# Hybrid layer: RWKV, dilated attention, convolution, gated merge and feed-forward

A Trainium2 kernel in raw Bass, and a series of changes to it. Each change is traced through the code, then its result is given.

Each engine runs its own instruction stream, and the streams are ordered only by semaphores, some of them wrapped in Signal with a fixed number of increments per pass. SP loads weight slots of KT * SC elements per partition into two w_raw buffers, ACT and Pool split each slot into w_hi and w_lo, and the PE multiplies with three matmuls per product into the eight PSUM banks of ps. The rwkv body runs NT passes, the first unrolled and the rest in a Fori loop, while the PE fills gaps with projection units that ACT evacuates from banks 6 and 7 and spills to DRAM. Later sections compute attention units, merge the branches under gates, and run the output and feed-forward projections. A Chain orders dependent instructions on one engine by waiting for each linked instruction.

## The inputs

The reference program's inputs, by name, type and shape:

~~~text
x: float32 [1, 512, 1024]
norm_mix_pre: float32 [1, 1024]
norm_mix_post: float32 [1, 1024]
norm_ffn_pre: float32 [1, 1024]
norm_ffn_post: float32 [1, 1024]
w_in: float32 [1, 1024, 8704]
rwkv_mu: float32 [1, 1792]
rwkv_w0: float32 [1, 512]
rwkv_w_up: float32 [1, 64, 512]
rwkv_a0: float32 [1, 512]
rwkv_a_up: float32 [1, 64, 512]
rwkv_g_up: float32 [1, 128, 512]
rwkv_k_k: float32 [1, 512]
rwkv_k_a: float32 [1, 512]
rwkv_r_k: float32 [1, 8, 64]
rwkv_ln_w: float32 [1, 512]
rwkv_ln_b: float32 [1, 512]
conv_w: float32 [1, 3, 512]
w_branch: float32 [1, 1280, 1024]
w_out: float32 [1, 1024, 1024]
w_ffn_in: float32 [1, 1024, 5632]
w_ffn_out: float32 [1, 2816, 1024]
~~~

## The kernel

This version passes the check below. Parts that the changes do not touch are left out, as marked.

~~~python
import math
from contextlib import ExitStack
import concourse.bass as bass
from concourse import mybir
def hybrid_layer(nc, x, norm_mix_pre, norm_mix_post, norm_ffn_pre, norm_ffn_post, w_in, rwkv_mu,
                 rwkv_w0, rwkv_w_up, rwkv_a0, rwkv_a_up, rwkv_g_up, rwkv_k_k, rwkv_k_a, rwkv_r_k,
                 rwkv_ln_w, rwkv_ln_b, conv_w, w_branch, w_out, w_ffn_in, w_ffn_out, out, spill):
    F = mybir.dt.float32
    R = mybir.dt.float32r
    I32 = mybir.dt.int32
    ALU = mybir.AluOpType
    ACT = mybir.ActivationFunctionType
    AX = mybir.AxisListType.X
    P = 128
    SEQ, D = x.shape[1], x.shape[2]
    NT = SEQ // P
    KT = D // P
    HD = 64
    NH = rwkv_r_k.shape[1]
    RW = NH * HD
    NJ = RW // P
    CW = conv_w.shape[2]
    CJ = CW // P
    HG, NG = 4, 3
    DILATION = (1, 4, 16)
    AJ = HG * NG * HD // P
    WINDOW = 128
    STRIDE = 4
    FT = w_ffn_out.shape[1] // P
    DFF = FT * P
    RT = rwkv_mu.shape[1] // P
    GATE0 = w_in.shape[2] - 3 * D
    PROJ_T = GATE0 // P
    CONV_T = 0
    ATT_T = RT + 3 * CJ
    SPILL_CONV, SPILL_ATT, SPILL_GATE = 0, 3 * CJ, PROJ_T - RT
    BT = 2 * NJ + 2
    NORM_EPS, GN_EPS = 1e-6, 64e-5
    DECAY = math.exp(-0.5)
    NEG = -3.0e38
    PAD = 2
    PITCH = SEQ + PAD
    LEVELS = 6
    SC = 256
    SLOT = KT * SC
    N_RWKV = RT * P // SC
    N_WIN = w_in.shape[2] // SC
    PER_T = 6
    S_REST = N_RWKV + NT * PER_T
    N_LEFT = N_WIN - S_REST
    N_MERGE, N_OUT, N_FIN, N_FOUT = D // SC, KT // 2, FT, FT // 2
    S_ATT = N_WIN
    S_MERGE = S_ATT + 1
    S_OUT = S_MERGE + N_MERGE
    S_FIN = S_OUT + N_OUT
    S_FOUT = S_FIN + N_FIN
    N_SLOTS = S_FOUT + N_FOUT
    C_MU = 0
    C_W0 = C_MU + RT
    C_A0 = C_W0 + NJ
    C_KK = C_A0 + NJ
    C_KA = C_KK + NJ
    C_RK = C_KA + NJ
    C_CONV = C_RK + NJ
    C_PRE = C_CONV + 3 * CJ
    C_FPRE = C_PRE + KT
    N_ROWS = C_FPRE + KT
    C_OMKA = 64
    S_X, S_Z, S_EPS = 0, 16, 60
    with ExitStack() as ctx:
        top = [(nc.sbuf_base + 63) // 64 * 64]
        def size(shape):
            return (4 * math.prod(shape[1:]) + 31) // 32 * 32
        def fixed(name, shape, dt=F):
            t = nc.alloc_sbuf_tensor_at(name, shape, dt, offset=top[0])
            top[0] += size(shape)
            return t
# ... lines 78 to 93 left out
        ARENA = top[0]
        def arena(name, shape, offset, dt=F):
            assert ARENA + offset + size(shape) <= nc.sbuf_usable_end, (name, offset)
            return nc.alloc_sbuf_tensor_at(name, shape, dt, offset=ARENA + offset), offset + size(shape)
        def up32(n):
            return (n + 31) // 32 * 32
# ... lines 100 to 103 left out
        AT_S = up32(RT * PITCH * 4)
        AT_C = up32((RT + CJ) * PITCH * 4)
        AT_Q = up32(ATT_T * PITCH * 4)
# ... lines 107 to 177 left out
        ps = ctx.enter_context(nc.psum_tensor("ps", [P, 8, SEQ], F))
        class Signal:
            def __init__(self, name, per=1):
                self.sem, self.per = ctx.enter_context(nc.semaphore(name)), per
            def at(self, turn=0, k=0):
                return turn * self.per + k + 1
        def sem(name):
            return ctx.enter_context(nc.semaphore(name))
# ... lines 186 to 204 left out
        sorted_ready, o_ready, stats_turned = sem("sorted_ready"), sem("o_ready"), sem("stats_turned")
        mix_max, mix_exp, mix_den, spread = sem("mix_max"), sem("mix_exp"), sem("mix_den"), sem("spread")
        y_c_ready = sem("y_c_ready")
        xm_ready, lora_ready, z_done, g_done = Signal("xm_ready"), Signal("lora_ready"), Signal("z_done"), Signal("g_done")
        z_ready, sig_ready, sums_run, exps_ready = Signal("z_ready"), Signal("sig_ready"), Signal("sums_run"), Signal("exps_ready")
        kk_ready, sq_ready, ssq_done, ssq_ready = Signal("kk_ready"), Signal("sq_ready"), Signal("ssq_done"), Signal("ssq_ready")
        norm_ready, ops_ready, g_ready = Signal("norm_ready"), Signal("ops_ready"), Signal("g_ready")
        toks_done, toks_ready, bonus_done = Signal("toks_done"), Signal("toks_ready"), Signal("bonus_done")
        mt_done, mt_ready = Signal("mt_done", NH), Signal("mt_ready", NH)
        q_done, q_ready = Signal("q_done", LEVELS - 1), Signal("q_ready", LEVELS)
        t_done, t_ready = Signal("t_done", LEVELS - 1), Signal("t_ready", LEVELS)
        tt_turned = Signal("tt_turned", LEVELS - 1)
        w_done, w_ready = Signal("w_done"), Signal("w_ready")
        x_done, x_ready = Signal("x_done", 2), Signal("x_ready", 2)
        u_done, u_ready = Signal("u_done", 2), Signal("u_ready", 2)
        s_done, s_ready = Signal("s_done", 2), Signal("s_ready", 2)
        y_done, y_mid, y_sq, y_var = Signal("y_done"), Signal("y_mid"), Signal("y_sq"), Signal("y_var")
        y_std, y_ready, y_turned, y_a_ready = Signal("y_std"), Signal("y_ready"), Signal("y_turned"), Signal("y_a_ready")
        state_zero = sem("state_zero")
        y_hi_ready, y_lo_ready = sem("y_hi_ready"), sem("y_lo_ready")
        att_tile_done = sem("att_tile_done")
        att_merged, pair_merged, merged_ready = sem("att_merged"), sem("pair_merged"), sem("merged_ready")
# ... lines 227 to 229 left out
        SPILLED = [16 * sum(1 for n in range(N_RWKV, N_WIN) if (n - N_RWKV) % 2 == b) for b in range(2)]
        block = ctx.enter_context(nc.Block())
        def cols(j0, n=1, lo=PAD, width=SEQ):
            return proj[:, j0:j0 + n, lo:lo + width]
        def q_row(gi, hh, which):
            rows, j = slice(HD * (hh % 2), HD * (hh % 2) + HD), hh // 2
            if gi == 0:
                return proj[rows, ATT_T + which * AJ + j, PAD:PAD + SEQ]
            return qk_sorted[rows, which, 2 * (gi - 1) + j]
        def sort_tokens(ap):
            return ap.rearrange("p (i r) -> p r i", r=STRIDE)
        def unsort(ap):
            return ap.rearrange("p (r i) -> p i r", r=STRIDE)
        def by_group(gi, ap):
            return ap if gi == 0 else unsort(ap)
        def token_blocks(ap):
            return ap.rearrange("p (i r) -> p i r", r=STRIDE)
        def over(ap, shape):
            return ap.unsqueeze(2).broadcast_to(shape)
        first_half = [lambda t, b=1 << l: t.rearrange("p h (n two b) -> p h n two b", two=2, b=b)[:, :, :, 0, :]
                      for l in range(LEVELS)]
        ATT_UNITS = [(gi, hh) for gi in range(NG) for hh in range(HG)]
        def blocks(gi):
            if gi == 0:
                return [(n, k) for n in range(NT) for k in range(max(0, n - 1), n + 1)]
            return [(r, r) for r in range(NT)]
        PART_ORDER = [*range(2 * NJ, BT), *range(2 * NJ)]
# ... lines 257 to 259 left out
        class Chain:
            def __init__(self, eng, s):
                self.eng, self.sem, self.base, self.k, self.per, self.turn = eng, s, 0, 0, 0, 0
            def link(self, ins):
                self.k += 1
                ins.then_inc(self.sem, 1)
                self.eng.wait_ge(self.sem, self.turn * self.per + self.base + self.k)
            def loop(self, per):
                self.base, self.k, self.per = self.base + self.k, 0, per
            def begin(self, turn):
                self.turn, self.k = turn, 0
            def end(self, turns):
                assert self.k == self.per, (self.k, self.per)
                self.base, self.k, self.per, self.turn = self.base + self.per * turns, 0, 0, 0
        def passes(eng, body, count):
            body(0)
            if count > 1:
                with eng.Fori(1, count, 1) as i:
                    body(i)
        @block.sync
        def _(sp):
# ... lines 281 to 285 left out
            def load(n, parts):
                b = par(n)
                if not (isinstance(n, int) and n < 2):
                    sp.wait_ge(lo_ready, n - 1)
                for dst, src in parts:
                    sp.dma_start(dst, src).then_inc(raw_loaded[b], 16)
            def par(n):
                return par.b
            half8 = lambda b: w_raw[:, b].rearrange("p (k c) -> p k c", k=KT)
            half2 = lambda b: w_raw[:, b].rearrange("p (k c) -> p k c", k=2)
            sp.dma_start(x_tok[:, 0:2], x[0].rearrange("(t p) d -> p t d", p=P)[:, 0:2]).then_inc(x_loaded[0], 16)
            par.b = 0
            load(0, [(half8(0), wi[0])])
            sp.dma_start(x_tok[:, 2:4], x[0].rearrange("(t p) d -> p t d", p=P)[:, 2:4]).then_inc(x_loaded[1], 16)
            par.b = 1
            load(1, [(half8(1), wi[1])])
            wi2 = w_in[0].rearrange("(k p) (n two c) -> n two p k c", p=P, c=SC, two=2)
            with sp.Fori(1, S_REST // 2 + 1, 1) as i:
                for b in range(2):
                    par.b = b
                    load(i * 2 + b, [(half8(b), wi2[i, b])])
            sd = spill.rearrange("t p s -> p t s")
            sp.wait_ge(xm_ready.sem, NT)
            for b in range(2):
                sp.wait_ge(spilled[b], 16 * (3 * CJ // 4))
            sp.dma_start(cols(CONV_T, 3 * CJ), sd[:, SPILL_CONV:SPILL_CONV + 3 * CJ]).then_inc(conv_loaded, 16)
            par.b = (S_REST + 1) % 2
            load(S_REST + 1, [(half8(par.b), wi[S_REST + 1])])
            sp.wait_ge(y_a_ready.sem, NT)
            for b in range(2):
                sp.wait_ge(spilled[b], 16 * (NT * PER_T // 2))
            sp.dma_start(cols(ATT_T, 3 * AJ), sd[:, SPILL_ATT:SPILL_ATT + 3 * AJ]).then_inc(qkv_loaded, 16)
            for n in range(S_REST + 2, N_WIN):
                par.b = n % 2
# ... lines 320 to 322 left out
            for g in range(N_MERGE):
                par.b = (S_MERGE + g) % 2
                load(S_MERGE + g, [(half8(par.b), wb[:, 0:2 * NJ, g * SC:(g + 1) * SC])])
                if g == 0:
                    for b in range(2):
                        sp.wait_ge(spilled[b], SPILLED[b])
                    sp.wait_ge(pv_done, len(ATT_UNITS))
                    gate = [sd[:, SPILL_GATE + br * KT:SPILL_GATE + (br + 1) * KT] for br in range(3)]
                    sp.dma_start(g_att[:], gate[2]).then_inc(g_att_loaded, 16)
                    sp.wait_ge(y_lo_ready, 2)
                if g >= 2:
                    sp.wait_ge(pair_merged, g - 1)
                for br in range(2):
                    sp.dma_start(g_ab[:, g % 2, br], gate[br][:, 2 * g:2 * g + 2]).then_inc(g_ab_loaded[g % 2], 16)
            for m in range(N_OUT):
                par.b = (S_OUT + m) % 2
                load(S_OUT + m, [(half2(par.b), wo[m])])
            sp.wait_ge(slot_used, S_OUT)
            sp.wait_ge(pair_merged, N_MERGE)
            sp.dma_start(x_in[:], x[0].rearrange("(t p) d -> p t d", p=P)).then_inc(xin_loaded, 16)
            sp.dma_start(gain_mix[:], norm_mix_post.broadcast_to((P, D))).then_inc(gains_loaded, 16)
            sp.dma_start(gain_ffn[:], norm_ffn_post.broadcast_to((P, D))).then_inc(gain_ffn_loaded, 16)
            wf2 = w_ffn_in[0].rearrange("(k p) (half n two c) -> n two half p k c", p=P, c=P, half=2, two=2)
            with sp.Fori(0, N_FIN // 2, 1) as i:
# ... lines 347 to 350 left out
            for m in range(N_FOUT):
                par.b = (S_FOUT + m) % 2
                load(S_FOUT + m, [(half2(par.b), wd[m])])
            sp.wait_ge(out_stored, 16 * NT)
        def raw_value(n, i=None, stride=2):
            extra = sum(1 for m in range(S_FIN, min(n + 1, S_FOUT)) if m % 2 == n % 2)
            value = 16 * (n // 2 + 1 + extra)
            if i is None:
                return value
            return i * (stride // 2 * (32 if n >= S_FIN else 16)) + value
# ... lines 361 to 392 left out
            def low(n, b):
                pool.wait_ge(hi_ready, n + 1)
                g.tensor_tensor(w_lo[:, b], w_raw[:, b], w_hi[:, b].bitcast(F), ALU.subtract).then_inc(lo_ready, 1)
# ... lines 396 to 409 left out
        def _(act):
# ... lines 411 to 413 left out
            def high(n, loaded, b):
                act.wait_ge(raw_loaded[b], loaded)
                if not (isinstance(n, int) and n < 2):
                    act.wait_ge(slot_used, n - 1)
                s.copy(w_hi[:, b], w_raw[:, b]).then_inc(hi_ready, 1)
            def root_mean_square(src, junk, c, done):
                link(s.activation(junk, src, ACT.Square, accum_out=stat[:, c:c + 1]))
                s.activation(stat[:, c:c + 1], stat[:, c:c + 1], ACT.Sqrt, bias=stat[:, S_EPS:S_EPS + 1],
                             scale=1.0 / D).then_inc(done, 1)
            def z_root_of(t, turn, slots):
                if t < NT - 1:
                    act.wait_ge(z_tile_done, turn * (NT - 1) + t + 1)
                else:
                    act.wait_ge(slot_used, slots)
                root_mean_square(ps[:, 2 * t:2 * t + 2].rearrange("p a b -> p (a b)"), squares[:], S_Z + t, z_root)
            def normed(turn, src, dst, f32, junk, ready, ahead):
                lag = 1 if turn else 0
                for i in range(NT + 2):
                    ahead(i)
                    j = i - lag
                    if 0 <= j < NT:
                        ready(j)
                        root_mean_square(src[:, j], junk, S_X + j, root_ready)
                        act.wait_ge(rstd_ready, turn * NT + j + 1)
                        s.activation(dst[:, j], src[:, j], ACT.Copy, scale=stat[:, S_X + j:S_X + j + 1]).then_inc(h_ready, 1)
                    if i >= 2:
                        c = slice((i - 2) * P, (i - 1) * P)
                        act.wait_ge(scaled, turn * NT + i - 1)
                        s.copy(a_hi[:, :, c], f32[:, :, c]).then_inc(a_hi_ready, 1)
            rows = [(rwkv_mu[0], RT, C_MU), (rwkv_w0[0], NJ, C_W0), (rwkv_a0[0], NJ, C_A0), (rwkv_k_k[0], NJ, C_KK),
                    (rwkv_k_a[0], NJ, C_KA), (norm_mix_pre[0], KT, C_PRE), (norm_ffn_pre[0], KT, C_FPRE)]
            for src, n, c in rows:
                act.dma_start(param_rows[c:c + n, :], src.rearrange("(a b) -> a b", b=P)).then_inc(rows_loaded, 16)
            act.dma_start(param_rows[C_RK:C_RK + NJ, :], rwkv_r_k[0].rearrange("(a b) c -> a (b c)", b=2)).then_inc(rows_loaded, 16)
            act.dma_start(param_rows[C_CONV:C_CONV + 3 * CJ, :],
                          conv_w[0].rearrange("k (a b) -> (k a) b", b=P)).then_inc(rows_loaded, 16)
            act.dma_start(lora_up[0:HD, :], rwkv_w_up[0]).then_inc(ups_loaded, 16)
            act.dma_start(lora_up[HD:P, :], rwkv_a_up[0]).then_inc(ups_loaded, 16)
# ... lines 452 to 456 left out
            act.wait_ge(params_ready, 1)
            act.dma_start(ln_wb[:, 0], rwkv_ln_w.broadcast_to((P, RW))).then_inc(ln_loaded, 16)
            act.dma_start(ln_wb[:, 1], rwkv_ln_b.broadcast_to((P, RW))).then_inc(ln_loaded, 16)
            for n in range(2, N_RWKV + 2):
                high(n, raw_value(n), n % 2)
            beside = spill[0:2 * NT * PER_T].rearrange("(i k two) p s -> i k p two s", k=PER_T, two=2)
            def rwkv(T):
                def need(sig_, k=0):
                    act.wait_ge(sig_.sem, sig_.at(T, k))
                def evacuate(q):
                    k, half = q // 2, q % 2
                    b = k % 2
                    if half == 0:
                        act.wait_ge(first_tile, T * PER_T + (k + 1))
                        if not (isinstance(T, int) and k < 2):
                            act.wait_ge(spilled[b], T * (8 * PER_T) + 16 * (k // 2))
                    else:
                        act.wait_ge(slot_used, T * PER_T + (N_RWKV + k + 1))
                    s.copy(spill_buf[:, b, half], ps[:, 6 + half]).then_inc(spill_copied, 1)
                    if half == 1:
                        act.wait_ge(spill_copied, T * (2 * PER_T) + (q + 1))
                        act.dma_start(beside[T, k], spill_buf[:, b]).then_inc(spilled[b], 16)
                        n = N_RWKV + k + 2
                        high(T * PER_T + n, raw_value(n, T, PER_T), n % 2)
# ... lines 481 to 488 left out
                need(g_done)
                s.copy(g_tok[:], ps[:, 2].rearrange("p (h c) -> p h c", h=NH)).then_inc(g_ready.sem, 1)
                evacuate(1)
                need(sums_run)
# ... lines 493 to 495 left out
                evacuate(2)
                need(ssq_ready)
                s.activation(sq[:], sq[:], ACT.Sqrt).then_inc(norm_ready.sem, 1)
                for q in (3, 4, 5):
                    evacuate(q)
                need(toks_done)
                s.copy(b_tok[:], ps[:, 4].rearrange("p (h c) -> p h c", h=NJ))
                s.copy(k_tok[:], ps[:, 5].rearrange("p (h c) -> p h c", h=NJ))
                s.copy(v_tok[:], ps[:, 0].rearrange("p (h c) -> p h c", h=NH)).then_inc(toks_ready.sem, 1)
                evacuate(6)
                evacuate(7)
                need(w_done)
                s.copy(wt[:], ps[:, 3:5].rearrange("p a (h t) -> p (a h) t", t=P)).then_inc(w_ready.sem, 1)
                for c in range(2):
                    r = slice(HD * c, HD * c + HD)
                    need(x_done, c)
                    s.copy(xs[r], ps[r, 4].rearrange("p (h v) -> p h v", h=NH)).then_inc(x_ready.sem, 1)
                    need(u_done, c)
                    s.copy(us[r], ps[r, 1].rearrange("p (h v) -> p h v", h=NH)).then_inc(u_ready.sem, 1)
                    if c == 0:
                        evacuate(8)
                need(y_mid)
# ... lines 518 to 524 left out
                dst = y_a[:].rearrange("p j (t c) -> p j t c", c=P)
                s.copy(dst[:, :, T], ps[:, 0].rearrange("p (j c) -> p j c", j=NJ)).then_inc(y_a_ready.sem, 1)
            act.wait_ge(state_zero, 1)
            passes(act, rwkv, NT)
            left = spill[2 * NT * PER_T:].rearrange("(n two) p s -> n p two s", two=2)
            def keep(m, bank):
                n, b = S_REST + m, (S_REST - N_RWKV + m) % 2
                act.wait_ge(slot_used, n + 1)
                act.wait_ge(spilled[b], 16 * ((n - N_RWKV) // 2))
                s.copy(spill_buf[:, b], ps[:, bank:bank + 2]).then_inc(spill_copied, 2)
                act.wait_ge(spill_copied, 2 * (n - N_RWKV) + 2)
                act.dma_start(left[m], spill_buf[:, b]).then_inc(spilled[b], 16)
                high(n + 2, raw_value(n + 2), n % 2)
# ... lines 538 to 540 left out
            for which in range(2):
                for j in range(4):
                    s.copy(qk_sorted[:, which, j].rearrange("p (r i) -> p r i", r=STRIDE),
                           sort_tokens(cols(ATT_T + which * AJ + 2 + j)[:, 0])).then_inc(sorted_ready, 1)
            n_units = len(ATT_UNITS)
            for u in range(n_units + 1):
# ... lines 547 to 557 left out
                if u > 0:
# ... lines 559 to 562 left out
                    if ATT_UNITS[w][0] == 0:
                        s.copy(pt_buf[:, w % 2], ps[:, 4:6].rearrange("p a b -> p (a b)")[:, 0:2 * SEQ - P]).then_inc(probs_t_ready, 1)
                    else:
                        s.copy(pt_buf[:, w % 2, 0:SEQ], ps[:, 4 + w % 2]).then_inc(probs_t_ready, 1)
            act.wait_ge(mix_max, 1)
            s.activation(weights[0:HG], weights[0:HG], ACT.Exp).then_inc(mix_exp, 1)
            keep(N_LEFT - 1, 6)
            def y_part(t):
                return y_a[:, t] if t < NJ else cols(CONV_T + t - NJ)[:, 0] if t < 2 * NJ else y_c[:, t - 2 * NJ]
            act.wait_ge(y_c_ready, 1)
            act.wait_ge(y_a_ready.sem, NT)
            for t in PART_ORDER:
                s.copy(y_hi[:, t], y_part(t)).then_inc(y_hi_ready, 1)
            high(S_ATT + 2, raw_value(S_ATT + 2), (S_ATT + 2) % 2)
            def gates(g):
                act.wait_ge(g_ab_loaded[g % 2], 32 * (g // 2 + 1))
                s.activation(g_ab[:, g % 2], g_ab[:, g % 2], ACT.Sigmoid).then_inc(g_ab_ready, 1)
# ... lines 580 to 583 left out
            for g in range(N_MERGE):
                high(S_MERGE + g + 2, raw_value(S_MERGE + g + 2), (S_MERGE + g) % 2)
                act.wait_ge(pair_merged, g + 1)
                s.copy(a_hi[:, 2 * g:2 * g + 2], merged[:, 2 * g:2 * g + 2]).then_inc(merged_ready, 1)
                if g + 2 < N_MERGE:
                    gates(g + 2)
# ... lines 590 to 616 left out
        def _(dve):
# ... lines 618 to 620 left out
            def recip_root(root, value, c, done=None):
                dve.wait_ge(root, value)
                last = v.reciprocal(stat[:, c:c + 1], stat[:, c:c + 1])
                link(last) if done is None else last.then_inc(done, 1)
            def add_normed(t, turn, xin, gain, dst, done):
                recip_root(z_root, turn * NT + t + 1, S_Z + t)
                link(v.scalar_tensor_tensor(out=row[:], in0=ps[:, 2 * t:2 * t + 2].rearrange("p a b -> p (a b)"),
                                            scalar=stat[:, S_Z + t:S_Z + t + 1], in1=gain[:], op0=ALU.mult, op1=ALU.mult))
                v.tensor_tensor(dst[:, t], xin[:, t], row[:], ALU.add).then_inc(done, 1)
                dve.wait_ge(done, t + 1)
# ... lines 631 to 662 left out
            def rwkv(T):
                def need(sig_, k=0):
                    dve.wait_ge(sig_.sem, sig_.at(T, k))
                r_, k_, v_ = xm[:, 0:NJ], xm[:, NJ:2 * NJ], xm[:, 2 * NJ:3 * NJ]
                four = (P, NJ, P)
                def par(c, n=NJ):
                    return over(params[:, c:c + n], (P, n, P))
# ... lines 670 to 706 left out
                need(ops_ready)
                link(v.tensor_copy(tt[:], ident[:].unsqueeze(1).broadcast_to((P, NH, P))))
                for h in range(NH):
                    need(mt_done, h)
                    v.tensor_tensor(mt[:, h].rearrange("p (a b) t -> p a b t", a=2),
                                    ps[:, 1 + h % 3].rearrange("p (a b t) -> p a b t", a=2, b=2),
                                    causal[:].unsqueeze(1).broadcast_to((P, 2, 2, P)), ALU.mult).then_inc(mt_ready.sem, 1)
                need(bonus_done)
                link(v.tensor_copy(small[:, 56:56 + NH], ps[:, 5, 0:NH]))
                need(mt_ready, NH - 1)
                link(v.transpose(wt[:], mt[:, :, 0]))
                for lv in range(LEVELS):
                    if lv == 0:
                        src = first_half[0](wt[:]).rearrange("p h n b -> p h (n b)")
                    else:
                        need(q_done, lv - 1)
                        src = ps[:, 0].rearrange("p (h c) -> p h c", h=NH)
                    v.tensor_tensor(qb[:], src, level_mask[:, lv].unsqueeze(1).broadcast_to((P, NH, HD)),
                                    ALU.mult).then_inc(q_ready.sem, 1)
                    dst = first_half[lv](tt[:])
                    if lv == 0:
                        need(q_ready, 0)
                        add = qb[:].rearrange("p h (n b) -> p h n b", b=1)
                    else:
                        need(t_done, lv - 1)
                        add = ps[:, 1].rearrange("p (h n b) -> p h n b", h=NH, b=1 << lv)
                    hn = "p h n b -> p (h n) b"
                    v.tensor_tensor(dst.rearrange(hn), dst.rearrange(hn), add.rearrange(hn), ALU.add).then_inc(t_ready.sem, 1)
                    if lv < LEVELS - 1:
                        need(t_ready, lv)
                        v.transpose(wt[:], tt[:]).then_inc(tt_turned.sem, 1)
                for c in range(2):
                    need(s_done, c)
                    link(v.tensor_tensor(state[:], state[:], ps[:, 2].rearrange("p (j h v) -> p j h v", j=NJ, h=2), ALU.add))
                    st = state[:].rearrange("p j h v -> p (j h) v")
                    v.tensor_tensor(st, st, over(small[:, 64 + 8 * c:72 + 8 * c], (P, NH, HD)), ALU.mult).then_inc(s_ready.sem, 1)
                need(y_done)
                y_ps = ps[:, 5].rearrange("p (h v) -> p h v", h=NH)
                full = (P, NH, HD)
                link(v.tensor_reduce(small[:, 40:40 + NH], y_ps, AX, ALU.add))
# ... lines 747 to 753 left out
                link(v.reciprocal(small[:, 48:48 + NH], small[:, 48:48 + NH]))
                link(v.tensor_tensor(y1[:], y1[:], over(small[:, 48:48 + NH], full), ALU.mult))
                lnw = [ln_wb[:, k].rearrange("p (h v) -> p h v", h=NH) for k in range(2)]
                link(v.tensor_tensor(y1[:], y1[:], lnw[0], ALU.mult))
                link(v.tensor_tensor(y1[:], y1[:], lnw[1], ALU.add))
                link(v.tensor_tensor(y1[:], y1[:], y2[:], ALU.add))
                need(g_ready)
                v.tensor_tensor(y1[:], y1[:], g_tok[:], ALU.mult).then_inc(y_ready.sem, 1)
                need(y_ready)
            ch.loop(25)
            def rwkv_pass(T):
                ch.begin(T)
                rwkv(T)
            passes(dve, rwkv_pass, NT)
            ch.end(NT)
            dve.wait_ge(dist_ready, 1)
            dve.wait_ge(y_a_ready.sem, NT)
            link(v.tensor_copy(dist_f[:], dist_i[:]))
            link(v.tensor_scalar(rem_i[:], dist_i[:], DILATION[2] // STRIDE - 1, None, ALU.bitwise_and))
# ... lines 773 to 798 left out
                for t in range(CJ):
                    tap = params[:, C_CONV + k * CJ + t:C_CONV + k * CJ + t + 1]
                    last = v.scalar_tensor_tensor(out=cols(X0 + t)[:, 0], in0=proj[:, C0 + t, k:k + SEQ], scalar=tap,
                                                  in1=cols(X0 + t)[:, 0], op0=ALU.mult, op1=ALU.add)
                link(last)
            link(v.tensor_tensor(cols(B0, CJ), cols(B0, CJ), cols(X0, CJ), ALU.mult))
            for t in range(AJ):
                dve.wait_ge(v_turned, t + 1)
                v.tensor_copy(cols(ATT_T + 2 * AJ + t)[:, 0], ps[:, t]).then_inc(v_ready, 1)
            dve.wait_ge(sorted_ready, 8)
            def keep_output(p):
                dve.wait_ge(pv_done, 2 * p + 2)
                gi, j = p // 2, p % 2
                if gi == 0:
                    v.tensor_copy(o_win[:, j], ps[:, 6 + p % 2]).then_inc(o_ready, 1)
                else:
                    v.tensor_copy(token_blocks(o_dil[:, gi - 1, j]), unsort(ps[:, 6 + p % 2])).then_inc(o_ready, 1)
            for u, (gi, hh) in enumerate(ATT_UNITS):
                dve.wait_ge(scores_done, u + 1)
                if u >= 2:
                    dve.wait_ge(probs_turned, u - 1)
                sb = 2 * (u % 2)
# ... lines 821 to 849 left out
                last = v.tensor_tensor(f(weights[row4, gi]), by_group(gi, ps[row4, gi]), f(top4), ALU.subtract)
            last.then_inc(mix_max, 1)
            dve.wait_ge(mix_exp, 1)
            link(v.tensor_tensor(den[row4, 0], weights[row4, 0], ps[row4, NG], ALU.mult))
            for gi in range(1, NG):
                link(v.tensor_tensor(token_blocks(den[row4, 1]), token_blocks(weights[row4, gi]), unsort(ps[row4, NG + gi]), ALU.mult))
                link(v.tensor_tensor(den[row4, 0], den[row4, 0], den[row4, 1], ALU.add))
            v.reciprocal(den[row4, 1], den[row4, 0]).then_inc(mix_den, 1)
            for j in range(2):
                dve.wait_ge(spread, 1 if j == 0 else 2)
                term = top_row[:]
                link(v.tensor_tensor(y_c[:, j], o_win[:, j], ps[:, NG * j], ALU.mult))
                for gi in range(1, NG):
                    link(v.tensor_tensor(term, o_dil[:, gi - 1, j], ps[:, NG * j + gi], ALU.mult))
                    link(v.tensor_tensor(y_c[:, j], y_c[:, j], term, ALU.add))
                if j == 0:
                    dve.wait_ge(spread, 2)
                last = v.tensor_tensor(y_c[:, j], y_c[:, j], ps[:, 6 + j], ALU.mult)
            last.then_inc(y_c_ready, 1)
            dve.wait_ge(y_c_ready, 1)
            def y_part(t):
                return y_a[:, t] if t < NJ else cols(CONV_T + t - NJ)[:, 0] if t < 2 * NJ else y_c[:, t - 2 * NJ]
# ... lines 872 to 920 left out
        def _(pe):
            t_ = nc.tensor
            def three(dst, w0, w1, a0, a1, first, last):
                t_.matmul(dst, w0, a0, start=first, stop=False)
                t_.matmul(dst, w0, a1, start=False, stop=False)
                return t_.matmul(dst, w1, a0, start=False, stop=last)
            def by_channel(b, bank, ahi, alo, col_tiles=2):
                wh = w_hi[:, b].rearrange("p (k c) -> p k c", k=KT)
                wl = w_lo[:, b].rearrange("p (k c) -> p k c", k=KT)
                for m in range(col_tiles):
                    c = slice(m * P, (m + 1) * P)
                    for k in range(KT):
                        last = three(ps[:, bank + m], wh[:, k, c], wl[:, k, c], ahi[:, k], alo[:, k], k == 0, k == KT - 1)
                return last
# ... lines 935 to 950 left out
            t_.transpose(ps[:, 7, 0:N_ROWS], param_rows[0:N_ROWS, :], ident[0:N_ROWS, 0:N_ROWS]).then_inc(rows_turned, 1)
            def turn_rows(src, turn):
                for t in range(NT):
                    pe.wait_ge(h_ready, turn * NT + t + 1)
                    for k in range(KT):
                        last = t_.transpose(ps[:, 2 * t + k // 4, k % 4 * P:(k % 4 + 1) * P], src[:, t, k * P:(k + 1) * P], ident[:])
                    last.then_inc(turned, 1)
# ... lines 958 to 961 left out
            def proj_pair(i):
                for b in range(2):
                    n = i * 2 + b
                    pe.wait_ge(lo_ready, n + 1)
                    if not isinstance(i, int):
                        pe.wait_ge(proj_out, n - 1)
                    by_channel(b, 2 * b, a_hi, a_lo).then_inc(slot_used, 1)
# ... lines 969 to 976 left out
            def rwkv(T):
                def need(sig_, k=0):
                    pe.wait_ge(sig_.sem, sig_.at(T, k))
                def heads(t, h):
                    r = slice(HD * (h % 2), HD * (h % 2) + HD)
                    return t[r, h // 2]
                units = iter(range(2 * PER_T * KT))
                def fill(count):
                    for _ in range(count):
                        u = next(units)
                        q, kt = u // KT, u % KT
                        k, half = q // 2, q % 2
                        b = (N_RWKV + k) % 2
                        if u % (2 * KT) == 0:
                            pe.wait_ge(lo_ready, T * PER_T + (N_RWKV + k + 1))
                        if kt == 0 and not (isinstance(T, int) and q < 2):
                            pe.wait_ge(spill_copied, T * (2 * PER_T) + (q - 1))
                        wh = w_hi[:, b].rearrange("p (k c) -> p k c", k=KT)
                        wl = w_lo[:, b].rearrange("p (k c) -> p k c", k=KT)
                        c = slice(half * P, (half + 1) * P)
                        last = three(ps[:, 6 + half], wh[:, kt, c], wl[:, kt, c], a_hi[:, kt], a_lo[:, kt], kt == 0, kt == KT - 1)
                        if kt == KT - 1:
                            last.then_inc(slot_used if half else first_tile, 1)
# ... lines 1000 to 1007 left out
                last.then_inc(z_done.sem, 1)
                t_.matmul(ps[:, 2], xm[:, RT - 1], g_up[:], start=True, stop=True).then_inc(g_done.sem, 1)
                fill(2)
                need(sq_ready)
                t_.matmul(ps[:, 3], head_ones[:], sq[:].rearrange("p j t -> p (j t)"), start=True, stop=True).then_inc(ssq_done.sem, 1)
                fill(34)
                need(ops_ready)
# ... lines 1015 to 1018 left out
                for h in range(NH):
# ... lines 1020 to 1024 left out
                    rhs = heads(ar, h).rearrange("p a t -> p (a t)")
                    t_.matmul(ps[:, bank, 0:2 * P], heads(bd, h), rhs, start=True, stop=True)
                    t_.matmul(ps[:, bank, 2 * P:4 * P], heads(kd, h), rhs, start=True, stop=True).then_inc(mt_done.sem, 1)
                fill(2)
                need(toks_ready)
                for j in range(NJ):
                    last = t_.matmul(ps[:, 5, 2 * j:2 * j + 2], rk[:, j], head_ones[:, ::HD], start=True, stop=True)
                last.then_inc(bonus_done.sem, 1)
                need(mt_ready, NH - 1)
                fill(2)
                for lv in range(1, LEVELS):
                    need(t_ready, lv - 1)
                    for h in range(NH):
                        rhs = tt[:, h].rearrange("p (n two b) -> p n two b", two=2, b=1 << lv)[:, :, 0]
                        last = t_.matmul(ps[:, 0, h * HD:(h + 1) * HD].rearrange("p (n b) -> p n b", b=1 << lv), mt[:, h, 0], rhs,
                                         start=True, stop=True)
                    last.then_inc(q_done.sem, 1)
                    fill(1)
                    need(q_ready, lv)
                    need(tt_turned, lv - 1)
                    for h in range(NH):
                        last = t_.matmul(ps[:, 1, h * HD:(h + 1) * HD], wt[:, h], qb[:, h], start=True, stop=True)
                    last.then_inc(t_done.sem, 1)
                    fill(2)
                need(t_ready, LEVELS - 1)
                for h in range(NH):
                    last = t_.transpose(ps[:, 3 + h // 4, h % 4 * P:(h % 4 + 1) * P], tt[:, h], ident[:])
                last.then_inc(w_done.sem, 1)
                fill(2)
                need(w_ready)
                for c in range(2):
                    r = slice(HD * c, HD * c + HD)
                    if c > 0:
                        need(s_ready, c - 1)
                    elif not isinstance(T, int):
                        pe.wait_ge(s_ready.sem, T * 2)
                    def pair(dst, a):
                        for j in range(NJ):
                            t_.matmul(ps[r, dst, j * P:(j + 1) * P], ar[:, j, a, r], state[:, j].rearrange("p h v -> p (h v)"),
                                      start=(j == 0), stop=False, skip_group_check=True)
                    def each(dst, lhs, rhs, end=False, rows=slice(0, P), hs=range(NH)):
                        for h in hs:
                            last = t_.matmul(ps[r, dst, h * HD:(h + 1) * HD], lhs[rows, h, r], rhs[rows, h], start=False, stop=end,
                                             skip_group_check=True)
                        return last
                    pair(4, 0)
                    each(4, mt[:, :, 2], v_tok, True).then_inc(x_done.sem, 1)
                    pair(5, 1)
                    each(5, mt[:, :, 3], v_tok, hs=range(NH - 1))
# ... lines 1074 to 1099 left out
            def left(m, bank):
                pe.wait_ge(lo_ready, S_REST + m + 1)
                by_channel((S_REST + m) % 2, bank, a_hi, a_lo).then_inc(slot_used, 1)
# ... lines 1103 to 1106 left out
            for t in range(AJ):
                vt = cols(ATT_T + 2 * AJ + t)[:, 0]
                for blk in range(NT):
                    src = vt[:, blk * P:(blk + 1) * P] if t < 2 else sort_tokens(vt)[:, blk]
                    last = t_.transpose(ps[:, t, blk * P:(blk + 1) * P], src, ident[:])
                last.then_inc(v_turned, 1)
            pe.wait_ge(sorted_ready, 8)
            pe.wait_ge(v_ready, AJ)
            def scores(u):
                gi, hh = ATT_UNITS[u]
                q, k = q_row(gi, hh, 0), q_row(gi, hh, 1)
                for n in range(NT):
                    if gi == 0:
                        k0 = max(0, n - 1)
                        dst = ps[:, 2 * (u % 2) + n // 2, (n % 2) * 2 * P + (P if n == 0 else 0):(n % 2 + 1) * 2 * P]
                    else:
                        k0 = n
                        dst = ps[:, 2 * (u % 2), n * P:(n + 1) * P]
                    last = t_.matmul(dst, q[:, n * P:(n + 1) * P], k[:, k0 * P:(n + 1) * P], start=True, stop=True)
                last.then_inc(scores_done, 1)
            def outputs(u):
# ... lines 1128 to 1162 left out
            left(N_LEFT - 1, 6)
            def spread_rows(dst, rows, j):
                return t_.matmul(dst, head_rows[0:HG, j * P:(j + 1) * P], rows, start=True, stop=True)
            pe.wait_ge(dist_ready, 2)
            pe.wait_ge(mix_exp, 1)
            for gi in range(NG):
                last = spread_rows(ps[:, gi], weights[0:HG, gi], 0)
            last.then_inc(spread, 1)
            pe.wait_ge(mix_den, 1)
            pe.wait_ge(spill_copied, 2 * (N_WIN - N_RWKV))
            for gi in range(NG):
                spread_rows(ps[:, NG + gi], weights[0:HG, gi], 1)
            for j in range(2):
                last = spread_rows(ps[:, 6 + j], den[0:HG, 1], j)
            last.then_inc(spread, 1)
            pe.wait_ge(y_lo_ready, 2)
            pe.wait_ge(lo_ready, S_ATT + 1)
            b = S_ATT % 2
            wh = w_hi[:, b].rearrange("p (k c) -> p k c", k=2)
            wl = w_lo[:, b].rearrange("p (k c) -> p k c", k=2)
            for m in range(KT):
                c = slice(m * P, (m + 1) * P)
                for k in range(2):
                    last = three(ps[:, m], wh[:, k, c], wl[:, k, c], y_hi[:, 2 * NJ + k], y_lo[:, 2 * NJ + k], k == 0, k == 1)
# ... lines 1187 to 1206 left out
            for m in range(N_OUT):
                pe.wait_ge(a_lo_ready, NT + m + 1)
                pe.wait_ge(lo_ready, S_OUT + m + 1)
                by_token((S_OUT + m) % 2, lambda k: a_hi[:, 2 * m + k], lambda k: a_lo[:, 2 * m + k],
                         m == 0, m == N_OUT - 1,
                         before=lambda t: pe.wait_ge(pair_merged, N_MERGE) if m == 0 and t == 2 else None).then_inc(slot_used, 1)
            turn_rows(h2_tok, 1)
            pe.wait_ge(scaled, 2 * NT)
            pe.wait_ge(a_lo_ready, NT + N_MERGE + NT)
            def ffn_in(i):
                for b in range(2):
                    n = i * 2 + b
                    pe.wait_ge(lo_ready, n + S_FIN + 1)
                    if not isinstance(i, int):
                        pe.wait_ge(f_act_ready, n - 1)
                    par = (S_FIN + b) % 2
                    by_channel(par, 2 * par, a_hi, a_lo).then_inc(slot_used, 1)
# ... lines 1224 to 1232 left out
_INS = ["x", "norm_mix_pre", "norm_mix_post", "norm_ffn_pre", "norm_ffn_post", "w_in", "rwkv_mu", "rwkv_w0", "rwkv_w_up",
        "rwkv_a0", "rwkv_a_up", "rwkv_g_up", "rwkv_k_k", "rwkv_k_a", "rwkv_r_k", "rwkv_ln_w", "rwkv_ln_b", "conv_w",
        "w_branch", "w_out", "w_ffn_in", "w_ffn_out"]
def kernel(**inputs):
# ... lines 1237 to 1241 left out
    for name in _INS:
        a = _np.ascontiguousarray(inputs[name])
        arrays[name] = a
        args.append(nc.dram_tensor(name, a.shape, mybir.dt.from_np(a.dtype), kind="ExternalInput").ap())
    shape = inputs["x"].shape
    args.append(nc.dram_tensor("out", shape, mybir.dt.float32, kind="ExternalOutput").ap())
    args.append(nc.dram_tensor("spill", ((inputs["w_in"].shape[2] - inputs["rwkv_mu"].shape[1]) // 128, 128, shape[1]), mybir.dt.float32, kind="Internal").ap())
# ... lines 1249 to 1252 left out
~~~

## The check

Each version is built for the chip and then run in the instruction-level simulator with its race detector on. The run must end, and the outputs must be finite and agree with the reference within bounds. A version can fail by a data race (a PSUM bank conflict among them), a semaphore race, a deadlock, NaN or inf, wrong values, a read of memory that it has not written, or a refusal by the build. The simulator fills memory that was never written with NaN and refuses most reads of bytes that still belong to an earlier tile.

## Change 1, to the kernel above

~~~diff
--- before.py
+++ after.py
@@ -805,9 +805,10 @@
             for t in range(AJ):
                 dve.wait_ge(v_turned, t + 1)
                 v.tensor_copy(cols(ATT_T + 2 * AJ + t)[:, 0], ps[:, t]).then_inc(v_ready, 1)
-            dve.wait_ge(sorted_ready, 8)
             def keep_output(p):
                 dve.wait_ge(pv_done, 2 * p + 2)
+                if p == 0:
+                    dve.wait_ge(sorted_ready, 8)
                 gi, j = p // 2, p % 2
                 if gi == 0:
                     v.tensor_copy(o_win[:, j], ps[:, 6 + p % 2]).then_inc(o_ready, 1)
@@ -856,7 +857,7 @@
                 link(v.tensor_tensor(den[row4, 0], den[row4, 0], den[row4, 1], ALU.add))
             v.reciprocal(den[row4, 1], den[row4, 0]).then_inc(mix_den, 1)
             for j in range(2):
-                dve.wait_ge(spread, 1 if j == 0 else 2)
+                dve.wait_ge(spread, 1 + j)
                 term = top_row[:]
                 link(v.tensor_tensor(y_c[:, j], o_win[:, j], ps[:, NG * j], ALU.mult))
                 for gi in range(1, NG):
~~~

The DVE's wait for sorted_ready to reach 8 moves from before the attention units into keep_output, at p == 0 after the pv_done wait, and the spread wait is rewritten as 1 + j. Two things are to be checked: whether every DVE write made before keep_output(0) stays ordered after the ACT copies into qk_sorted, and whether each wait on spread covers the ps banks read after it.

ACT sorts in the loops `for which in range(2)` and `for j in range(4)`, so its copies into qk_sorted bring sorted_ready to 8. With AJ equal to 6 they read proj tiles ATT_T + 2 to ATT_T + 5 and ATT_T + 8 to ATT_T + 11. The DVE's six v copies stood above the old wait too, and they write ATT_T + 12 to ATT_T + 17, which are other tiles. The next DVE code is the unit loop, which opens with `dve.wait_ge(scores_done, u + 1)`. The PE has `pe.wait_ge(sorted_ready, 8)` above the definition of scores, and a matmul inside scores raises scores_done. A scores_done of 1 therefore already implies all eight copies, and keep_output(0) finds sorted_ready at 8.

`1 + j` gives 1 and 2, the same values as the old expression. The first increment of spread follows the matmuls into banks 0 to 2, which are all that j == 0 reads before its inner wait for 2. The second sits on the matmul into bank 7, issued after those into banks 3 to 6, and TensorE completes matmuls in program order. Every bank is written before it is read.

Verdict: it passes the check.

Result: the version passed the check.

## Change 2, to the kernel above

~~~diff
--- before.py
+++ after.py
@@ -1115,6 +1115,8 @@
             def scores(u):
                 gi, hh = ATT_UNITS[u]
                 q, k = q_row(gi, hh, 0), q_row(gi, hh, 1)
+                if gi == 1 and hh == 0:
+                    pe.wait_ge(sorted_ready, 8)
                 for n in range(NT):
                     if gi == 0:
                         k0 = max(0, n - 1)
@@ -1169,12 +1171,12 @@
                 last = spread_rows(ps[:, gi], weights[0:HG, gi], 0)
             last.then_inc(spread, 1)
             pe.wait_ge(mix_den, 1)
+            for gi in range(NG):
+                last = spread_rows(ps[:, NG + gi], weights[0:HG, gi], 1)
+            last.then_inc(spread, 1)
             pe.wait_ge(spill_copied, 2 * (N_WIN - N_RWKV))
-            for gi in range(NG):
-                spread_rows(ps[:, NG + gi], weights[0:HG, gi], 1)
             for j in range(2):
-                last = spread_rows(ps[:, 6 + j], den[0:HG, 1], j)
-            last.then_inc(spread, 1)
+                spread_rows(ps[:, 6 + j], den[0:HG, 1], j).then_inc(spread, 1)
             pe.wait_ge(y_lo_ready, 2)
             pe.wait_ge(lo_ready, S_ATT + 1)
             b = S_ATT % 2
~~~

The PE gains a sorted_ready wait in scores, issues the second spread_rows group before its spill_copied wait, and increments spread after that group and after each of the two den matmuls. Two things are to be checked: whether banks NG to NG + 2 of ps are free once mix_den is reached, and whether the DVE's spread waits cover the matmuls into ps[:, 6 + j] before y_c uses them.

The DVE's products for den read ps[row4, NG] to ps[row4, NG + 2], banks 3 to 5. Each goes through link, ahead of the reciprocal that raises mix_den. ACT's copies of banks 4 and 5 into pt_buf precede its Exp on one in-order queue, and the PE has waited for mix_exp. Banks 3 to 5 are free, and the added sorted_ready wait repeats one already passed.

Spread now reaches 2 after banks 3 to 5, 3 after bank 6 and 4 after bank 7, yet the DVE still waits for 2 before `ps[:, 6 + j]`. Behind Exp, ACT runs `keep(N_LEFT - 1, 6)`, which copies ps[:, 6:8]. The PE waits for that copy through spill_copied, now after raising spread to 2. The DVE is ordered behind ACT only as far as mix_exp, ahead of the copy.

At j == 0 both engines can read bank 6 at once, which the Trainium skill's PSUM page forbids, reads included. The DVE read is also unordered with the den matmul into bank 6, but that matmul is held behind ACT's copy, so the copy is the earlier partner.

Verdict: it fails with a data race.

Result: the version failed with a data race.

~~~text
PsumBankConflict: PSUM bank conflict (core 0): DVE READ(ps) and the earlier Activation READ(ps) both use PSUM bank 6, partitions 0-31, and nothing orders them: the earlier instruction is Activation instruction #291 and engine DVE is only synchronized with Activation instructions through #290. Two engines may not access one 2048-byte PSUM bank within the same 32-partition quadrant at the same time, reads included and whether or not their bytes overlap (here partitions 0-127 on Activation and 0-127 on DVE): the bank is one single-ported RAM per partition and the hardware does not arbitrate. On trn2 the NEFF runs to completion and NRT reports TRAINIUM_NC_ERROR_TYPE_PSUM_COLLISION (NRT_EXEC_COMPLETED_WITH_ERR, code 1004), a colliding read can return corrupted data and a colliding Activation or DVE write is mostly dropped; measured for every pairing of a PE write, an Activation read or write and a DVE read or write in one block, clean across quadrants and across banks. Order the two with a semaphore wait, or put them on different banks. (neuron-cc's scheduler fences such pairs, in a pass concourse does not run; Tile serializes the accesses to each PSUM bank.)
[cut]
~~~

## Change 3, to the kernel above

This one passes the check and is taken as given; a later change starts from it.

~~~diff
--- before.py
+++ after.py
@@ -211,10 +211,9 @@
         norm_ready, ops_ready, g_ready = Signal("norm_ready"), Signal("ops_ready"), Signal("g_ready")
         toks_done, toks_ready, bonus_done = Signal("toks_done"), Signal("toks_ready"), Signal("bonus_done")
         mt_done, mt_ready = Signal("mt_done", NH), Signal("mt_ready", NH)
-        q_done, q_ready = Signal("q_done", LEVELS - 1), Signal("q_ready", LEVELS)
+        q_done, q_ready = Signal("q_done", LEVELS), Signal("q_ready", LEVELS)
         t_done, t_ready = Signal("t_done", LEVELS - 1), Signal("t_ready", LEVELS)
-        tt_turned = Signal("tt_turned", LEVELS - 1)
-        w_done, w_ready = Signal("w_done"), Signal("w_ready")
+        w_done, w_ready = Signal("w_done", LEVELS), Signal("w_ready", LEVELS)
         x_done, x_ready = Signal("x_done", 2), Signal("x_ready", 2)
         u_done, u_ready = Signal("u_done", 2), Signal("u_ready", 2)
         s_done, s_ready = Signal("s_done", 2), Signal("s_ready", 2)
@@ -502,10 +501,11 @@
                 s.copy(b_tok[:], ps[:, 4].rearrange("p (h c) -> p h c", h=NJ))
                 s.copy(k_tok[:], ps[:, 5].rearrange("p (h c) -> p h c", h=NJ))
                 s.copy(v_tok[:], ps[:, 0].rearrange("p (h c) -> p h c", h=NH)).then_inc(toks_ready.sem, 1)
-                evacuate(6)
-                evacuate(7)
-                need(w_done)
-                s.copy(wt[:], ps[:, 3:5].rearrange("p a (h t) -> p (a h) t", t=P)).then_inc(w_ready.sem, 1)
+                for lv in range(LEVELS):
+                    need(w_done, lv)
+                    s.copy(wt[:], ps[:, 3:5].rearrange("p a (h t) -> p (a h) t", t=P)).then_inc(w_ready.sem, 1)
+                    if lv in (2, 4):
+                        evacuate(5 + lv // 2)
                 for c in range(2):
                     r = slice(HD * c, HD * c + HD)
                     need(x_done, c)
@@ -713,16 +713,10 @@
                                     causal[:].unsqueeze(1).broadcast_to((P, 2, 2, P)), ALU.mult).then_inc(mt_ready.sem, 1)
                 need(bonus_done)
                 link(v.tensor_copy(small[:, 56:56 + NH], ps[:, 5, 0:NH]))
-                need(mt_ready, NH - 1)
-                link(v.transpose(wt[:], mt[:, :, 0]))
                 for lv in range(LEVELS):
-                    if lv == 0:
-                        src = first_half[0](wt[:]).rearrange("p h n b -> p h (n b)")
-                    else:
-                        need(q_done, lv - 1)
-                        src = ps[:, 0].rearrange("p (h c) -> p h c", h=NH)
-                    v.tensor_tensor(qb[:], src, level_mask[:, lv].unsqueeze(1).broadcast_to((P, NH, HD)),
-                                    ALU.mult).then_inc(q_ready.sem, 1)
+                    need(q_done, lv)
+                    v.tensor_tensor(qb[:], ps[:, 0].rearrange("p (h c) -> p h c", h=NH),
+                                    level_mask[:, lv].unsqueeze(1).broadcast_to((P, NH, HD)), ALU.mult).then_inc(q_ready.sem, 1)
                     dst = first_half[lv](tt[:])
                     if lv == 0:
                         need(q_ready, 0)
@@ -732,9 +726,6 @@
                         add = ps[:, 1].rearrange("p (h n b) -> p h n b", h=NH, b=1 << lv)
                     hn = "p h n b -> p (h n) b"
                     v.tensor_tensor(dst.rearrange(hn), dst.rearrange(hn), add.rearrange(hn), ALU.add).then_inc(t_ready.sem, 1)
-                    if lv < LEVELS - 1:
-                        need(t_ready, lv)
-                        v.transpose(wt[:], tt[:]).then_inc(tt_turned.sem, 1)
                 for c in range(2):
                     need(s_done, c)
                     link(v.tensor_tensor(state[:], state[:], ps[:, 2].rearrange("p (j h v) -> p j h v", j=NJ, h=2), ALU.add))
@@ -760,7 +751,7 @@
                 need(g_ready)
                 v.tensor_tensor(y1[:], y1[:], g_tok[:], ALU.mult).then_inc(y_ready.sem, 1)
                 need(y_ready)
-            ch.loop(25)
+            ch.loop(24)
             def rwkv_pass(T):
                 ch.begin(T)
                 rwkv(T)
@@ -1031,27 +1022,38 @@
                     last = t_.matmul(ps[:, 5, 2 * j:2 * j + 2], rk[:, j], head_ones[:, ::HD], start=True, stop=True)
                 last.then_inc(bonus_done.sem, 1)
                 need(mt_ready, NH - 1)
-                fill(2)
-                for lv in range(1, LEVELS):
-                    need(t_ready, lv - 1)
+                for lv in range(LEVELS):
+                    b = 1 << lv
+                    if lv > 0:
+                        need(t_ready, lv - 1)
                     for h in range(NH):
-                        rhs = tt[:, h].rearrange("p (n two b) -> p n two b", two=2, b=1 << lv)[:, :, 0]
-                        last = t_.matmul(ps[:, 0, h * HD:(h + 1) * HD].rearrange("p (n b) -> p n b", b=1 << lv), mt[:, h, 0], rhs,
+                        src = ident[:] if lv == 0 else tt[:, h]
+                        rhs = src.rearrange("p (n two b) -> p n two b", two=2, b=b)[:, :, 0]
+                        last = t_.matmul(ps[:, 0, h * HD:(h + 1) * HD].rearrange("p (n b) -> p n b", b=b), mt[:, h, 0], rhs,
                                          start=True, stop=True)
                     last.then_inc(q_done.sem, 1)
-                    fill(1)
-                    need(q_ready, lv)
-                    need(tt_turned, lv - 1)
-                    for h in range(NH):
-                        last = t_.matmul(ps[:, 1, h * HD:(h + 1) * HD], wt[:, h], qb[:, h], start=True, stop=True)
-                    last.then_inc(t_done.sem, 1)
-                    fill(2)
+                    if lv == 0:
+                        fill(2)
+                    else:
+                        if lv > 1:
+                            need(w_ready, lv - 2)
+                        for h in range(NH):
+                            last = t_.transpose(ps[:, 3 + h // 4, h % 4 * P:(h % 4 + 1) * P], tt[:, h], ident[:])
+                        last.then_inc(w_done.sem, 1)
+                        fill(1)
+                        need(q_ready, lv)
+                        need(w_ready, lv - 1)
+                        for h in range(NH):
+                            last = t_.matmul(ps[:, 1, h * HD:(h + 1) * HD], wt[:, h], qb[:, h], start=True, stop=True)
+                        last.then_inc(t_done.sem, 1)
+                        fill(2)
                 need(t_ready, LEVELS - 1)
+                need(w_ready, LEVELS - 2)
                 for h in range(NH):
                     last = t_.transpose(ps[:, 3 + h // 4, h % 4 * P:(h % 4 + 1) * P], tt[:, h], ident[:])
                 last.then_inc(w_done.sem, 1)
                 fill(2)
-                need(w_ready)
+                need(w_ready, LEVELS - 1)
                 for c in range(2):
                     r = slice(HD * c, HD * c + HD)
                     if c > 0:
~~~

## Change 4, on top of change 3

~~~diff
--- before.py
+++ after.py
@@ -723,6 +723,7 @@
                         add = qb[:].rearrange("p h (n b) -> p h n b", b=1)
                     else:
                         need(t_done, lv - 1)
+                        need(w_done, lv - 1)
                         add = ps[:, 1].rearrange("p (h n b) -> p h n b", h=NH, b=1 << lv)
                     hn = "p h n b -> p (h n) b"
                     v.tensor_tensor(dst.rearrange(hn), dst.rearrange(hn), add.rearrange(hn), ALU.add).then_inc(t_ready.sem, 1)
~~~

The DVE now also waits on w_done at index lv - 1, after its t_done wait, before adding into tt at each level above 0. Two things are to be checked: whether index lv - 1 of w_done counts the transposes that read tt at that same level in every pass, and whether the PE can reach that increment without needing the t_ready which the waiting add will signal.

In the version it starts from, `Signal("w_done", LEVELS)` has six increments per pass, so need(w_done, lv - 1) waits for 6T + lv. In each pass the PE raises w_done once at each of the levels 1 to 5, on the last head's transpose of tt, and once more after the loop. Level lv's transposes are thus the increment that brings the count to 6T + lv, in the first pass and in every later one.

At level lv the PE asks for t_ready at index lv - 1 and, above level 1, for w_ready at lv - 2. It then transposes and raises w_done, waits for q_ready and w_ready, and issues the matmuls into ps[:, 1], the last of which raises t_done. Only afterwards does it ask for t_ready at index lv, at the next level or in `need(t_ready, LEVELS - 1)`.

The DVE reaches the new line behind need(t_done, lv - 1). The Trainium skill's TensorE page states that matmuls complete in program order, and a PE transpose is a matmul, so that t_done already implies w_done at 6T + lv. The wait is met on arrival and closes no circle.

Verdict: it passes the check.

Result: the version passed the check.

## Change 5, to the kernel above

~~~diff
--- before.py
+++ after.py
@@ -297,6 +297,7 @@
             par.b = 0
             load(0, [(half8(0), wi[0])])
             sp.dma_start(x_tok[:, 2:4], x[0].rearrange("(t p) d -> p t d", p=P)[:, 2:4]).then_inc(x_loaded[1], 16)
+            sp.wait_ge(rows_loaded, 16 * 9)
             par.b = 1
             load(1, [(half8(1), wi[1])])
             wi2 = w_in[0].rearrange("(k p) (n two c) -> n two p k c", p=P, c=SC, two=2)
~~~

The SP queue now waits for rows_loaded to reach 144 before it loads the second weight slot into w_raw. Two things are to be checked: whether the ACT queue's DMAs into param_rows bring rows_loaded to 16 * 9, and whether the ACT can issue all of them without first waiting on raw_loaded[1] or anything else that SP issues after the new wait.

The list rows has seven entries, and the loop over it issues one DMA into param_rows for each, with `.then_inc(rows_loaded, 16)`. The DMAs for rwkv_r_k and conv_w follow with the same increment. Nine DMAs at 16 make 144, which equals 16 * 9, so the count meets the wait exactly when all nine have landed.

In the ACT block, high, root_mean_square, z_root_of and normed are definitions, which issue instructions only when they are called. The wait `act.wait_ge(raw_loaded[b], loaded)` is inside high, and its calls stand below the nine DMAs. The loop body is only the dma_start, and the sources are kernel inputs in DRAM, so nothing that SP loads feeds them. The Trainium skill's DMA page adds that DMA engines do not wait on semaphores; they consume their queues, so the nine finish whatever SP is doing.

SP has by then issued both halves of x_tok and load(0). Its wait ends when the parameter rows are in, load(1) follows and raises raw_loaded[1] by the same 16, and no wait of ACT's closes a circle with it.

Verdict: it passes the check.

Result: the version passed the check.
